# A change to a kernel

A Trainium2 kernel in raw Bass. Each change is traced through the code before it is run; then its result is given, and at the end why.

## The inputs

From the reference program:

~~~python
D_MODEL = 1024
BATCH = 1
SEQ = 256
DEPTH = 1
DEC_BATCH = 8
DEC_SEQ = 8
PAST_LEN = 2048
PAGE_SIZE = 128
D_CONV = D_MODEL // 2
CONV_WIDTH = 31
DN_HEADS = 4
DN_HEAD_DIM = 128
DN_WIDTH = DN_HEADS * DN_HEAD_DIM
SHORT_WIDTH = 4
DELTA_CHUNK = 64
N_EXPERTS = 32
TOP_K = 4
D_FF = D_MODEL
SWIGLU_LIMIT = 7.0
SWIGLU_ALPHA = 1.702
MOE_BLOCK = 128
EPS = 1e-6
D_IN = 2 * D_CONV + 4 * DN_WIDTH + 2 * DN_HEADS + 2 * D_MODEL
kernel_name = "hybrid_conformer_conv_gated_deltanet_moe_step"
_drawn_inputs = setup_inputs
def setup_inputs(seed: int = 0) -> dict:
    key = jax.random.key(seed)
    ks = jax.random.split(key, 32)
    f32 = jnp.float32
    def nrm(k, shape, scale):
        return jax.random.normal(k, shape, f32) * scale
    dt = jnp.exp(jax.random.uniform(ks[12], (DEPTH, DN_HEADS), f32)
                 * (np.log(0.1) - np.log(0.001)) + np.log(0.001))
    dt_bias = dt + jnp.log(-jnp.expm1(-dt))
    return {
        'x_prompt': nrm(ks[0], (BATCH, SEQ, D_MODEL), 1.0),
        'x_sample': nrm(ks[1], (DEC_BATCH, DEC_SEQ, D_MODEL), 1.0),
        'state_conv': nrm(ks[2], (DEPTH, DEC_BATCH, CONV_WIDTH - 1, D_CONV), 0.5),
        'state_short_conv': nrm(ks[3], (DEPTH, DEC_BATCH, SHORT_WIDTH - 1, 3 * DN_WIDTH), 1.0),
        'state_delta': nrm(ks[4], (DEPTH, DEC_BATCH, DN_HEADS, DN_HEAD_DIM, DN_HEAD_DIM), 0.05),
        'norm1_g': 1.0 + nrm(ks[5], (DEPTH, D_MODEL), 0.02),
        'w_in': nrm(ks[6], (DEPTH, D_MODEL, D_IN), D_MODEL ** -0.5),
        'conv_dw_w': nrm(ks[7], (DEPTH, CONV_WIDTH, D_CONV), CONV_WIDTH ** -0.5),
        'conv_dw_b': nrm(ks[8], (DEPTH, D_CONV), 0.02),
        'conv_ln_g': 1.0 + nrm(ks[9], (DEPTH, D_CONV), 0.02),
        'conv_ln_b': nrm(ks[10], (DEPTH, D_CONV), 0.02),
        'w_conv_out': nrm(ks[11], (DEPTH, D_CONV, D_MODEL), D_CONV ** -0.5),
        'short_conv_w': nrm(ks[13], (DEPTH, SHORT_WIDTH, 3 * DN_WIDTH), SHORT_WIDTH ** -0.5),
        'a_log': jnp.log(jax.random.uniform(ks[14], (DEPTH, DN_HEADS), f32, 1.0, 16.0)),
        'dt_bias': dt_bias,
        'delta_norm_g': 1.0 + nrm(ks[15], (DEPTH, DN_HEAD_DIM), 0.02),
        'w_delta_out': nrm(ks[16], (DEPTH, DN_WIDTH, D_MODEL), DN_WIDTH ** -0.5),
        'w_merge_out': nrm(ks[17], (DEPTH, D_MODEL, D_MODEL), D_MODEL ** -0.5),
        'norm2_g': 1.0 + nrm(ks[18], (DEPTH, D_MODEL), 0.02),
        'router_w': nrm(ks[19], (DEPTH, D_MODEL, N_EXPERTS), D_MODEL ** -0.5),
        'router_b': nrm(ks[20], (DEPTH, N_EXPERTS), 0.01),
        'w_gate_up': nrm(ks[21], (DEPTH, N_EXPERTS, D_MODEL, 2 * D_FF), D_MODEL ** -0.5),
        'b_gate_up': nrm(ks[22], (DEPTH, N_EXPERTS, 2 * D_FF), 0.01),
        'w_down': nrm(ks[23], (DEPTH, N_EXPERTS, D_FF, D_MODEL), D_FF ** -0.5),
        'b_down': nrm(ks[24], (DEPTH, N_EXPERTS, D_MODEL), 0.01),
        'final_norm_g': 1.0 + nrm(ks[25], (D_MODEL,), 0.02),
    }
def setup_inputs(seed=0):
    import zlib
    import numpy as np
    out = dict(_drawn_inputs(seed))
    spreads = {}
    factors = {'b_gate_up': 8.0, 'b_down': 8.0, 'final_norm_g': 2.796}
    for name, (base, spread) in spreads.items():
        noise = np.random.default_rng([zlib.crc32(name.encode()), seed]).standard_normal(out[name].shape)
        drawn = base * np.exp(spread * noise) if base else spread * noise
        out[name] = __import__('jax').numpy.asarray(drawn.astype(out[name].dtype))
    for name, factor in factors.items():
        out[name] = (out[name] * factor).astype(out[name].dtype)
    return out
~~~

## The kernel

This version passes the check below. Parts that the changes do not touch are left out, as marked.

~~~python
from contextlib import ExitStack
import numpy as np
import concourse.bass as bass
from concourse import mybir
ALU = mybir.AluOpType
ACT = mybir.ActivationFunctionType
F32 = mybir.dt.float32
I32 = mybir.dt.int32
U32 = mybir.dt.uint32
P = 128
D = 1024
KD = D // P
NP, NSEQ, TS = 256, 8, 8
NS = NSEQ * TS
N = NP + NS
TILES = [(0, 128), (128, 128), (256, 64)]
NT = len(TILES)
CW, SW = 31, 4
CC = 4
QC = 12
H = 4
E = 32
SLOTS = 64
LATE = 32
LATER = (N - SLOTS) // LATE
EPS = 1e-6
# ... lines 27 to 32 stand in the diff
LEVELS = 7
# ... lines 34 to 40 stand in the diff
          ("incl_s", NS), ("same_s", NS), ("seq_s", NSEQ), ("iota", N), ("later", LATER)]
def offsets(fields):
# ... lines 43 to 47 left out
PAR, NPAR = offsets(PARAMS)
CON, NCON = offsets(CONSTS)
# ... lines 50 to 69 left out
class Steps:
    def __init__(self, sem, base=0):
        self.sem, self.base, self.n = sem, base, 0
    def done(self, instruction):
        instruction.then_inc(self.sem, 1)
        self.n += 1
    def wait(self, engine):
        engine.wait_ge(self.sem, self.base + self.n)
def hybrid_step(nc, xT, x_prompt, x_sample, w_main, w_ab, params, consts, conv_state, short_state,
# ... lines 79 to 81 left out
    with ExitStack() as ctx:
        made = {}
        def sem(name):
            if name not in made:
                made[name] = ctx.enter_context(nc.semaphore(name))
            return made[name]
        SIZE = 53200
        arena = ctx.enter_context(nc.sbuf_tensor("arena", [P, SIZE], F32))
        ps = ctx.enter_context(nc.psum_tensor("ps", [P, 8, 512], F32))
        def region(at, *shape):
            n = int(np.prod(shape))
            assert at + n <= SIZE, (at, shape)
            v = arena[:, at:at + n]
            if len(shape) == 1:
                return v
# ... lines 97 to 103 stand in the diff
        def take(*shape):
            r = region(at[0], *shape)
# ... lines 106 to 109 left out
        ident = take(P)
# ... lines 111 to 114 left out
        late_at = at[0]
# ... lines 116 to 122 left out
        bg = take(512)
# ... lines 124 to 134 left out
        def rows(t):
            return slice(0, P) if t < 2 else slice(P - NS, P)
# ... lines 137 to 140 left out
        x_fm = region(4096, KD, N)
        hT = region(6656, KD, N)
# ... lines 143 to 147 left out
        def early(*shape):
            r = region(f[0], *shape)
            f[0] += int(np.prod(shape))
            return r
        qext = early(QC, SEXT)
        qkv = early(QC, N)
        s0 = early(NSEQ * H, P)
# ... lines 155 to 160 stand in the diff
        ab = early(NT, 8)
        gd = early(NT, H)
# ... lines 163 to 172 stand in the diff
        wco = s0.rearrange("p a b -> p (a b)").rearrange("p (k n) -> p k n", k=CC)
        wdo = region(15416, H, D)
# ... lines 175 to 184 left out
        kg, vb, mT, w_sb, vnew = (region(late_at + n * NT * H * P, NT, H, P) for n in range(5))
        w2T = region(late_at + 2 * NT * H * P, H, NS)
        s_p = region(14848, H, P)
# ... lines 188 to 197 stand in the diff
        topi = region(12472, NT, 8).bitcast(U32)
        topf = region(12496, NT, 8)
        hot = region(12520, E)
        mask = region(12640, NT, E)
# ... lines 202 to 204 left out
        yout = region(2048, NT, D)
        def cst(name, rows=P):
            o, w = CON[name]
            return con[0:rows, o:o + w]
# ... lines 209 to 215 stand in the diff
        sc_w = prm("sc_w").rearrange("p (j w) -> p j w", j=QC)
        cext_s = cext[:, :, CPW:].rearrange("p j (s w) -> p j s w", s=NSEQ)
        qext_s = qext[:, :, SPW:].rearrange("p j (s w) -> p j s w", s=NSEQ)
        def seqs(a):
            return a[:, NP:N].rearrange("p (s t) -> p s t", s=NSEQ)
        def heads(b, rows, n):
            return ps[0:rows, b, :].rearrange("p (h n) -> p h n", h=H)[:, :, 0:n]
        def over(a, rows, *shape):
            return a.to_broadcast([rows, *shape])
        def tok(t):
            return slice(TILES[t][0], TILES[t][0] + TILES[t][1])
        block = ctx.enter_context(nc.Block())
        @block.sync
        def _(sp):
            sp.dma_start(x_fm, xT).then_inc(sem("ld_xT"), 16)
            sp.dma_start(wab, w_ab).then_inc(sem("ld_ab"), 16)
            for j in range(RING):
                sp.dma_start(wring[:, j], w_main[j]).then_inc(sem(f"ld_w{j}"), 16)
            with sp.Fori(1, NCH // RING) as i:
                for j in range(RING):
                    sp.wait_ge(sem("u_mm"), i * RING + (j - RING + 1))
                    sp.dma_start(wring[:, j], w_main[bass.ds(i * RING + j, 1)].rearrange(
                        "o p k n -> (o p) k n")).then_inc(sem(f"ld_w{j}"), 16)
            sp.wait_ge(sem("short_done"), 1)
            sp.wait_ge(sem("qext_out"), 16 * (1 + NSEQ))
# ... lines 241 to 250 stand in the diff
                                 .rearrange("o (k p) n -> p (o k) n", p=P)).then_inc(sem(f"ld_gu{p}_{r}"), 16)
            def load_dn(e):
# ... lines 253 to 264 stand in the diff
            def released(e):
                sp.wait_ge(sem("y_mm"), e + 1)
                later = sp.value_load(flags[0:1, bass.ds(e * LATER, 1)], min_val=0, max_val=1)
                with sp.If(later):
# ... lines 269 to 279 left out
            released(E - 2)
            load_dn(E - 1)
            released(E - 1)
# ... lines 283 to 288 stand in the diff
                pool.dma_start(cext_s[:, j, :, 0:CW - 1], conv_state[:, j]).then_inc(sem("ld_hist"), 16)
            for s in range(NSEQ):
                pool.dma_start(qext_s[:, :, s, 0:SW - 1], short_state[:, :, s]).then_inc(sem("ld_hist"), 16)
            pool.dma_start(xs[:, 0:2], x_prompt.rearrange("(t p) n -> p t n", p=P)).then_inc(sem("ld_x"), 16)
            pool.dma_start(xs[0:NS, 2], x_sample).then_inc(sem("ld_x"), 16)
            pool.dma_start(wco, w_conv_out.rearrange("(k p) n -> p k n", p=P)).then_inc(sem("ld_wco"), 16)
            pool.wait_ge(sem("glu"), 2 * CC)
            pool.wait_ge(sem("ld_hist"), 16 * (CC + NSEQ))
            pool.dma_start(conv_p, cext[:, :, CPW - (CW - 1):CPW]).then_inc(sem("cext_out"), 16)
            for j in range(CC):
                pool.dma_start(conv_s[:, j], cext_s[:, j, :, TS:]).then_inc(sem("cext_out"), 16)
            pool.wait_ge(sem("u_evac"), Z0)
            pool.dma_start(short_p, qext[:, :, SPW - (SW - 1):SPW]).then_inc(sem("qext_out"), 16)
# ... lines 302 to 310 stand in the diff
            pool.wait_ge(sem("y_stored"), 32)
            for name, value in FRONT_STORES:
                pool.wait_ge(sem(name), value)
        @block.scalar
        def _(act):
# ... lines 316 to 338 stand in the diff
                    act.activation(sg[:, c], src, ACT.Sigmoid).then_inc(sem("u_evac"), 1)
                elif c < Q0:
                    act.activation(csq[:, c - VAL0], src, ACT.Copy).then_inc(sem("u_evac"), 1)
                elif c < Z0:
                    act.activation(qext[:, c - Q0, SW - 1:SPW], src[:, 0:NP], ACT.Copy)
                    act.activation(qext_s[:, c - Q0, :, SW - 1:], seqs(src), ACT.Copy).then_inc(sem("u_evac"), 1)
                elif c < GA0:
                    act.activation(zs[:, c - Z0], src, ACT.Silu).then_inc(sem("u_evac"), 1)
                elif c < GB0:
# ... lines 348 to 356 stand in the diff
                               bias=prm("ln_b")[:, j:j + 1]).then_inc(sem("c_act"), 1)
            act.wait_ge(sem("short_done"), 1)
# ... lines 359 to 365 stand in the diff
                if t == 0:
                    act.wait_ge(sem("co_done"), 1)
                act.activation(eg[:, :, tok(t)], heads(0, P, n), ACT.Exp).then_inc(sem("eg_ready"), 1)
                act.wait_ge(sem("d_pre"), t + 1)
                act.activation(dT[0:n, :, tok(t)], dT[0:n, :, tok(t)], ACT.Exp).then_inc(sem("d_exp"), 1)
# ... lines 371 to 390 left out
            act.activation(oT[:, :, P:2 * P], heads(7, P, P), ACT.Copy).then_inc(sem("o_copied"), 1)
            act.wait_ge(sem("x_mm"), 1)
            act.wait_ge(sem("w2_read"), 1)
            xv = ps[:, 2, :].rearrange("p (h s a t) -> p h s a t", h=H, s=NSEQ, a=2)
            for h in range(H):
                i = act.activation(oT[:, h, NP:].rearrange("p (s t) -> p s t", s=NSEQ), xv[:, h, :, 1], ACT.Copy)
# ... lines 397 to 403 stand in the diff
                if t:
                    act.wait_ge(sem("x2_ss"), t)
# ... lines 406 to 414 left out
            act.wait_ge(sem("routed"), 1)
# ... lines 416 to 419 left out
            with act.Fori(0, E // 2) as i:
                for p in range(2):
# ... lines 422 to 435 left out
                    later = act.value_load(flags[0:1, bass.ds(e * LATER, 1)], min_val=0, max_val=1)
                    with act.If(later):
                        with act.Fori(0, LATER) as b:
                            f = act.value_load(flags[0:1, bass.ds(e * LATER + b, 1)], min_val=0, max_val=1)
                            with act.If(f):
# ... lines 441 to 445 left out
                                act.activation(actb[0:2 * LATE], tmp[0:2 * LATE], ACT.Sigmoid,
                                               scale=ALPHA).then_inc(sem("late_sig"), 1)
# ... lines 448 to 454 left out
            for t in range(NT):
                n = TILES[t][1]
                act.activation(yout[0:n, t], xs[0:n, t], ACT.Square,
                               accum_out=stat[0:n, t:t + 1]).then_inc(sem("x2_ss"), 1)
# ... lines 459 to 512 stand in the diff
            pe.wait_ge(sem("co_evac"), KD)
            for t in range(NT):
                n = TILES[t][1]
                incl = cst("incl") if t < 2 else cst("incl_s", NS)
# ... lines 517 to 616 left out
            for h in range(H):
# ... lines 618 to 620 left out
                for c in range(2):
                    i = pe.matmul(ps[:, 6 + c, :], kg[0:NS, 2, h],
# ... lines 623 to 631 stand in the diff
                if m >= 4:
                    pe.wait_ge(sem("do_evac"), m - 3)
                elif m >= 2:
                    pe.wait_ge(sem("s_s_done"), H)
                for h in range(H):
                    i = pe.matmul(ps[:, 4 + m % 4, 0:N], wdo[:, h, m * P:(m + 1) * P], oT[:, h],
# ... lines 638 to 649 stand in the diff
                if k >= 2:
                    pe.wait_ge(sem("h2_evac"), k - 1)
                for t in range(NT):
                    n = TILES[t][1]
# ... lines 654 to 660 stand in the diff
                                  start=(k == 0), stop=(k == KD - 1))
            i.then_inc(sem("router_mm"), 1)
            pe.wait_ge(sem("gates_ready"), NT)
# ... lines 664 to 680 stand in the diff
                    pe.matmul(ps[0:TILES[t][1], banks[t][c], :], gmT[0:E, tok(t)],
                              bdn[0:E, c * 512:(c + 1) * 512], start=True, stop=True).then_inc(sem("bd_mm"), 1)
            def gather(slots, ready, done, i):
# ... lines 684 to 725 left out
            pe.wait_ge(sem("routed"), 1)
            pe.wait_ge(sem("ld_bg"), 16)
# ... lines 728 to 731 left out
            with pe.Fori(0, E // 2) as i:
                for p in range(2):
# ... lines 734 to 756 left out
                    later = pe.value_load(flags[0:1, bass.ds(e * LATER, 1)], min_val=0, max_val=1)
# ... lines 758 to 786 left out
        def _(dve):
            step = Steps(sem("vector_step"))
            def link(instruction):
                step.done(instruction)
                step.wait(dve)
            tt, ts, stt, cp = dve.tensor_tensor, dve.tensor_scalar, dve.scalar_tensor_tensor, dve.tensor_copy
            def root(y, v, temp, count):
                dve.wait_ge(sem("root_out"), count)
                link(dve.reciprocal(y, y))
# ... lines 796 to 804 stand in the diff
            root(rb_y, rb, rb_t, 1)
# ... lines 806 to 822 stand in the diff
                dve.wait_ge(sem("u_evac"), VAL0 + j + 1)
                tt(cext[:, j, CW - 1:CPW], csq[:, j, 0:NP], sg[:, j, 0:NP], ALU.mult).then_inc(sem("glu"), 1)
                tt(cext_s[:, j, :, CW - 1:], seqs(csq[:, j]), seqs(sg[:, j]), ALU.mult).then_inc(sem("glu"), 1)
            dve.wait_ge(sem("glu"), 2 * CC)
            for j in range(CC):
                ts(cacc[:, j, 0:NP], cext[:, j, 0:NP], dw_w[:, j, 0:1], prm("dw_b")[:, j:j + 1],
                   ALU.mult, ALU.add).then_inc(sem("conv_step"), 1)
                ts(seqs(cacc[:, j]), cext_s[:, j, :, 0:TS], dw_w[:, j, 0:1], prm("dw_b")[:, j:j + 1],
                   ALU.mult, ALU.add).then_inc(sem("conv_step"), 1)
            with dve.Fori(1, CW) as w:
                for j in range(CC):
                    dve.wait_ge(sem("conv_step"), 2 * CC * w + (2 * j + 1 - 2 * CC))
                    stt(out=cacc[:, j, 0:NP], in0=cext[:, j, bass.ds(w, NP)], scalar=dw_w[:, j, bass.ds(w, 1)],
                        in1=cacc[:, j, 0:NP], op0=ALU.mult, op1=ALU.add).then_inc(sem("conv_step"), 1)
# ... lines 837 to 880 stand in the diff
            for t in range(NT):
                n = TILES[t][1]
                dve.wait_ge(sem("prep_mm"), t + 1)
                tt(kbT[:, :, tok(t)], heads(1, P, n), kT[:, :, tok(t)], ALU.mult).then_inc(sem("kb1"), 1)
                step.done(cp(sm[0:n, t], ps[0:n, 2, 0:8]))
                tt(vbT[:, :, tok(t)], heads(1, P, n), vT[:, :, tok(t)], ALU.mult).then_inc(sem("kb_ready"), 1)
# ... lines 887 to 959 left out
            for h in range(H):
# ... lines 961 to 967 left out
                for c in range(2):
                    i = tt(s0v[:, h, 4 * c:4 * c + 4], s0v[:, h, 4 * c:4 * c + 4],
                           ps[:, 6 + c, :].rearrange("p (s n) -> p s n", s=4), ALU.add)
                    if c == 0:
                        step.done(i)
                i.then_inc(sem("s_s_done"), 1)
            dve.wait_ge(sem("o_mm"), 3)
# ... lines 975 to 985 stand in the diff
                tt(mixed[:, m], mixed[:, m], rb, ALU.add).then_inc(sem("do_evac"), 1)
                dve.wait_ge(sem("do_evac"), m + 1)
# ... lines 988 to 991 left out
                    dve.wait_ge(sem("m_mm"), 2 * t + c + 1)
# ... lines 993 to 995 left out
            ts(stat, stat, 1.0 / D, EPS, ALU.mult, ALU.add).then_inc(sem("root_in"), 1)
            root(stat_y, stat, stat_t, 5)
            for t in range(NT):
                n = TILES[t][1]
                ts(h2_of(t), xs[0:n, t], stat_y[0:n, t:t + 1], None, ALU.mult).then_inc(sem("h2_ready"), 1)
# ... lines 1001 to 1016 stand in the diff
                cp(topf[r, t], topi[r, t]).then_inc(sem("top_ready"), 1)
            dve.wait_ge(sem("top_ready"), NT)
            for t in range(NT):
                r = rows(t)
# ... lines 1021 to 1034 left out
            for t in range(NT):
                r = rows(t)
                step.done(stt(out=pos[r, t, 0:E], in0=ps[r, 4, t * E:(t + 1) * E], scalar=1.0, in1=mask[r, t],
                              op0=ALU.add, op1=ALU.mult))
            step.wait(dve)
            for t in range(NT):
                r = rows(t)
# ... lines 1042 to 1048 stand in the diff
                n = TILES[t][1]
                for c in range(2):
# ... lines 1051 to 1055 left out
            dve.memset(stat, 0.0).then_inc(sem("routed"), 1)
# ... lines 1057 to 1067 left out
            def move_x(out, slots, mm, ready, i):
                dve.wait_ge(mm, i)
                src = ps[:, 3, 0:8 * slots].rearrange("p (j c s) -> p j c s", j=4, c=2)
# ... lines 1071 to 1084 left out
            def add(t, mm, done, i):
# ... lines 1086 to 1090 left out
            dve.wait_ge(sem("routed"), 1)
            blocks = dve.alloc_register("dve_blocks")
            dve.reg_mov(blocks, 0)
            first = lambda r: iota[r, 0:SLOTS]
# ... lines 1095 to 1097 left out
            with dve.Fori(0, E // 2) as i:
                for p in range(2):
# ... lines 1100 to 1112 left out
                    later = dve.value_load(flags[0:1, bass.ds(e * LATER, 1)], min_val=0, max_val=1)
# ... lines 1114 to 1132 left out
            dve.wait_ge(sem("ld_bg"), 32)
            dve.wait_ge(sem("x2_ss"), 2 * NT)
            ts(stat, stat, 1.0 / D, EPS, ALU.mult, ALU.add).then_inc(sem("root_in"), 1)
# ... lines 1136 to 1146 left out
OUTS = [("y_prompt", (NP, D)), ("y_sample", (NS, D)), ("conv_p", (P, CC, CW - 1)),
        ("short_p", (P, QC, SW - 1)), ("delta_p", (H, P, P)), ("conv_s", (P, CC, NSEQ, CW - 1)),
        ("short_s", (P, QC, NSEQ, SW - 1)), ("delta_s", (NSEQ, H, P, P))]
def lay_out(i):
# ... lines 1151 to 1154 left out
    cut = np.cumsum([0, dc, dc, qk, dn, H, H, D, D])
    val, gate, qkv, z, a, b, ga, gb = (w_in[:, s:t] for s, t in zip(cut, cut[1:]))
    main = np.concatenate([gate, val, qkv, z, ga, gb], axis=1)
    par = {"g1": chunks(i["norm1_g"][0]), "g2": chunks(i["norm2_g"][0]),
# ... lines 1159 to 1176 left out
def kernel(**inputs):
# ... lines 1178 to 1191 left out
    y_p, y_s, conv_p, short_p, delta_p, conv_s, short_s, delta_s = (r[f"out_{name}"] for name, _ in OUTS)
    def rows(a, lead):
        a = a.reshape(P, a.shape[1], lead, a.shape[-1])
        return np.ascontiguousarray(a.transpose(2, 3, 1, 0).reshape(1, lead, a.shape[-1], -1))
# ... lines 1196 to 1198 left out
~~~

## The check

Each version is built for the chip and then run in the instruction-level simulator with its race detector on. The run must end, and the outputs must be finite and agree with the reference within bounds. A version can fail by a data race, a semaphore race, a deadlock, NaN or inf, wrong values, a read of memory that it has not written, or a refusal by the build. The simulator fills memory that was never written with NaN and refuses most reads of bytes that still belong to an earlier tile.

## Change 1, to the kernel above

~~~diff
--- before.py
+++ after.py
@@ -27,6 +27,7 @@
 LIMIT, ALPHA = 7.0, 1.702
 GATE0, VAL0, Q0, K0, V0, Z0, GA0, GB0, NCH = 0, 4, 8, 12, 16, 20, 24, 32, 40
 RING = 4
+MEAN_AT = NCH - 3 * RING
 CPW, CSW = CW - 1 + NP, CW - 1 + TS
 SPW, SSW = SW - 1 + NP, SW - 1 + TS
 CEXT, SEXT = CPW + NSEQ * CSW, SPW + NSEQ * SSW
@@ -34,7 +35,7 @@
 SAMPLE_LEVELS = 3
 Q_SCALE = P ** -0.5
 COMBINE_BANKS = [(6, 7), (4, 5), (6, 7)]
-FRONT_STORES = [("cext_out", 16 * (1 + CC)), ("qext_out", 16 * (1 + NSEQ)), ("s_out", 32)]
+FRONT_STORES = [("cext_out", 16 * (1 + CC)), ("qext_out", 16 * (1 + NSEQ)), ("s_p_out", 16), ("s_s_out", 16)]
 PARAMS = [("g1", KD), ("g2", KD), ("dw_w", CC * CW), ("dw_b", CC), ("ln_g", CC), ("ln_b", CC),
           ("sc_w", QC * SW), ("dn_g", 1), ("a_log", H), ("dt_bias", H), ("router_b", E)]
 CONSTS = [("ident", P), ("ones", P), ("incl", P), ("before", P), ("levels", LEVELS * P),
@@ -97,7 +98,7 @@
             names = "abcd"[:len(shape)]
             return v.rearrange(f"p ({' '.join(names)}) -> p {' '.join(names)}",
                                **{m: s for m, s in zip(names[1:], shape[1:])})
-        gu = [region(0, KD, 2 * D), region(KD * 2 * D, KD, 2 * D)]
+        gu = [region(KD * 2 * D, KD, 2 * D), region(0, KD, 2 * D)]
         dn = region(2 * KD * 2 * D, KD, D)
         base = 2 * KD * 2 * D + KD * D
         at = [base]
@@ -155,6 +156,7 @@
         sgA, sgB = early(KD, N), early(KD, N)
         zs = early(H, N)
         mixed = early(KD, N)
+        unit = early(P)
         con = early(NCON)
         par = early(NPAR)
         wab = early(KD, 8)
@@ -163,10 +165,7 @@
         beta = early(NT, H)
         t1, t2 = early(NT, H), early(NT, H)
         rb, rb_y, rb_t = early(N), early(N), early(N)
-        qk_y = region(6656, KD, N)
-        qk_t = region(late_at, KD, N)
-        on_y = region(8960, H, N)
-        on_t = region(0, H, N)
+        head_ss, head_y, head_t = early(NT, 2 * H), early(NT, 2 * H), early(NT, 2 * H)
         sm = early(NT, 8)
         ekl = early(NT, H)
         assert f[0] <= base, f[0]
@@ -188,10 +187,12 @@
         oT = region(1280, H, N)
         osq = region(7680, H, N)
         vm = region(10240, NSEQ, P)
-        wm = region(0, KD, D)
-        h2T = region(8192, KD, N)
-        rw = region(10752, KD, E)
-        bdn = region(11008, D)
+        wm = [region(2560 + k * D, D) for k in range(5)] + [region(11776 + k * D, D) for k in range(3)]
+        h2T = region(0, KD, N)
+        rw = region(14848, KD, E)
+        late_ones, late_before = region(15104, P), region(15232, P)
+        late_later, late_bias = region(15360, LATER), region(15368, E)
+        bdn = region(10240, D)
         gmT = region(12032, N)
         logit = region(12352, NT, E)
         top = region(12448, NT, 8)
@@ -209,7 +210,7 @@
         def prm(name):
             o, w = PAR[name]
             return par[:, o:o + w]
-        ones, before, cid = cst("ones"), cst("before"), cst("ident")
+        ones, cid = cst("ones"), cst("ident")
         levels = cst("levels").rearrange("p (l n) -> p l n", l=LEVELS)
         qT, kT, vT = qkv[:, 0:H], qkv[:, H:2 * H], qkv[:, 2 * H:3 * H]
         dw_w = prm("dw_w").rearrange("p (j w) -> p j w", j=CC)
@@ -241,10 +242,18 @@
             sp.dma_start(wdo, w_delta_out.rearrange("(k p) n -> p k n", p=P)).then_inc(sem("ld_wdo"), 16)
             sp.wait_ge(sem("co_mm"), KD)
             sp.dma_start(s0, state_delta.rearrange("s h k v -> k (s h) v")).then_inc(sem("ld_s0"), 16)
-            sp.wait_ge(sem("do_mm"), KD)
-            sp.dma_start(wm, w_merge_out.rearrange("(k p) n -> p k n", p=P)).then_inc(sem("ld_wm"), 16)
+            sp.wait_ge(sem("o_done"), 1)
+            sp.wait_ge(sem("s_p_out"), 16)
+            w_merge = w_merge_out.rearrange("(k p) n -> p k n", p=P)
+            sp.dma_start(region(2560, 5, D), w_merge[:, 0:5]).then_inc(sem("ld_wm"), 16)
+            sp.dma_start(region(11776, 3, D), w_merge[:, 5:8]).then_inc(sem("ld_wm"), 16)
             sp.dma_start(rw, router_w.rearrange("(k p) n -> p k n", p=P)).then_inc(sem("ld_rw"), 16)
             sp.dma_start(bdn[0:E], b_down).then_inc(sem("ld_rw"), 16)
+            for out, name in ((late_ones, "ones"), (late_before, "before"), (late_later, "later")):
+                o, w = CON[name]
+                sp.dma_start(out, consts[:, o:o + w]).then_inc(sem("ld_rw"), 16)
+            sp.dma_start(late_bias, params[:, PAR["router_b"][0]:PAR["router_b"][0] + E]).then_inc(sem("ld_rw"), 16)
+            sp.dma_start(bg, b_gate_up).then_inc(sem("ld_bg"), 16)
             def load_gu(e, p):
                 for r in range(KD // 2):
                     sp.dma_start(gu[p][:, 2 * r:2 * r + 2], w_gate_up[bass.ds(e, 1), 2 * r * P:2 * (r + 1) * P, :]
@@ -253,12 +262,13 @@
                 for r in range(2):
                     sp.dma_start(dn[:, 4 * r:4 * r + 4], w_down[bass.ds(e, 1), 4 * r * P:4 * (r + 1) * P, :]
                                  .rearrange("o (k p) n -> p (o k) n", p=P)).then_inc(sem(f"ld_dn{r}"), 16)
-            sp.wait_ge(sem("routed"), 1)
+            sp.wait_ge(sem("do_evac"), KD)
             for name, value in FRONT_STORES:
                 sp.wait_ge(sem(name), value)
-            sp.dma_start(bg, b_gate_up).then_inc(sem("ld_bg"), 16)
             load_gu(0, 0)
+            sp.wait_ge(sem("m_mm"), 2 * NT)
             load_dn(0)
+            sp.wait_ge(sem("routed"), 1)
             load_gu(1, 1)
             blocks = sp.alloc_register("sp_blocks")
             sp.reg_mov(blocks, 0)
@@ -283,6 +293,7 @@
             sp.dma_start(fg, final_g.rearrange("(o n) -> o n", o=1).to_broadcast([P, D])).then_inc(sem("ld_bg"), 16)
         @block.gpsimd
         def _(pool):
+            pool.memset(unit, 1.0).then_inc(sem("unit_ready"), 1)
             pool.memset(cext[:, :, 0:CW - 1], 0.0).then_inc(sem("zeros"), 1)
             pool.memset(qext[:, :, 0:SW - 1], 0.0).then_inc(sem("zeros"), 1)
             for j in range(CC):
@@ -302,9 +313,9 @@
             for s in range(NSEQ):
                 pool.dma_start(short_s[:, :, s], qext_s[:, :, s, TS:]).then_inc(sem("qext_out"), 16)
             pool.wait_ge(sem("s_p_done"), 2)
-            pool.dma_start(delta_p.rearrange("h k v -> k h v"), s_p).then_inc(sem("s_out"), 16)
+            pool.dma_start(delta_p.rearrange("h k v -> k h v"), s_p).then_inc(sem("s_p_out"), 16)
             pool.wait_ge(sem("s_s_done"), H)
-            pool.dma_start(delta_s.rearrange("s h k v -> k (s h) v"), s0).then_inc(sem("s_out"), 16)
+            pool.dma_start(delta_s.rearrange("s h k v -> k (s h) v"), s0).then_inc(sem("s_s_out"), 16)
             pool.wait_ge(sem("y_out"), NT)
             pool.dma_start(y_prompt.rearrange("(t p) n -> p t n", p=P), yout[:, 0:2]).then_inc(sem("y_stored"), 16)
             pool.dma_start(y_sample, yout[0:NS, 2]).then_inc(sem("y_stored"), 16)
@@ -316,23 +327,16 @@
             def root(y, v, count):
                 act.wait_ge(sem("root_in"), count)
                 act.activation(y, v, ACT.Sqrt).then_inc(sem("root_out"), 1)
+            act.dma_start(par, params).then_inc(sem("ld_par"), 16)
             act.dma_start(con, consts).then_inc(sem("ld_con"), 16)
-            act.dma_start(par, params).then_inc(sem("ld_con"), 16)
             act.dma_start(ident, consts[:, CON["ident"][0]:CON["ident"][0] + P]).then_inc(sem("ld_con"), 16)
             act.dma_start(iota, consts[:, CON["iota"][0]:CON["iota"][0] + N]).then_inc(sem("ld_con"), 16)
             act.wait_ge(sem("ld_xT"), 16)
             for k in range(KD):
                 act.activation(mixed[:, k], x_fm[:, k], ACT.Square).then_inc(sem("x_squared"), 1)
-            act.wait_ge(sem("ld_con"), 64)
-            act.activation(prm("a_log"), prm("a_log"), ACT.Exp).then_inc(sem("decay_act"), 1)
             root(rb_y, rb, 1)
-            act.wait_ge(sem("sp_in"), 1)
-            act.activation(t2, t2, ACT.Exp, scale=-1.0).then_inc(sem("decay_act"), 1)
-            act.wait_ge(sem("sp_in"), 2)
-            act.activation(t2, t2, ACT.Ln).then_inc(sem("decay_act"), 1)
-            act.activation(beta, ab[:, :, H:2 * H], ACT.Sigmoid).then_inc(sem("decay_act"), 1)
             act.wait_ge(sem("x_norm_mm"), 1)
-            for c in range(NCH):
+            def evacuate(c):
                 act.wait_ge(sem("u_mm"), c + 1)
                 src = ps[:, c % 4, 0:N]
                 if c < VAL0:
@@ -348,9 +352,15 @@
                     act.activation(sgA[:, c - GA0], src, ACT.Sigmoid).then_inc(sem("u_evac"), 1)
                 else:
                     act.activation(sgB[:, c - GB0], src, ACT.Sigmoid).then_inc(sem("u_evac"), 1)
+            for c in range(MEAN_AT + 1):
+                evacuate(c)
             act.wait_ge(sem("c_centred"), 1)
             act.activation(csq, cacc, ACT.Square).then_inc(sem("c_squared"), 1)
+            for c in range(MEAN_AT + 1, MEAN_AT + RING):
+                evacuate(c)
             root(rb_y, rb, 2)
+            for c in range(MEAN_AT + RING, MEAN_AT + 2 * RING):
+                evacuate(c)
             act.wait_ge(sem("c_normed"), 1)
             for j in range(CC):
                 act.activation(cacc[:, j], cacc[:, j], ACT.Silu, scale=prm("ln_g")[:, j:j + 1],
@@ -359,7 +369,16 @@
             act.activation(qkv, qkv, ACT.Silu).then_inc(sem("qkv_act"), 1)
             act.wait_ge(sem("qkv_act"), 1)
             act.activation(x_fm, qkv[:, 0:2 * H], ACT.Square).then_inc(sem("qkv_act"), 1)
-            root(qk_y, x_fm, 3)
+            act.wait_ge(sem("ld_par"), 16)
+            act.activation(prm("a_log"), prm("a_log"), ACT.Exp).then_inc(sem("decay_act"), 1)
+            root(head_y, head_ss, 3)
+            act.wait_ge(sem("sp_in"), 1)
+            act.activation(t2, t2, ACT.Exp, scale=-1.0).then_inc(sem("decay_act"), 1)
+            act.wait_ge(sem("sp_in"), 2)
+            act.activation(t2, t2, ACT.Ln).then_inc(sem("decay_act"), 1)
+            act.activation(beta, ab[:, :, H:2 * H], ACT.Sigmoid).then_inc(sem("decay_act"), 1)
+            for c in range(MEAN_AT + 2 * RING, NCH):
+                evacuate(c)
             for t in range(NT):
                 n = TILES[t][1]
                 act.wait_ge(sem("prep_mm"), t + 1)
@@ -397,7 +416,7 @@
                 i.then_inc(sem("o_copied"), 1)
             act.wait_ge(sem("o_done"), 1)
             act.activation(osq, oT, ACT.Square).then_inc(sem("o_squared"), 1)
-            root(on_y, osq, 4)
+            root(head_y, head_ss, 4)
             act.wait_ge(sem("x2_done"), 2 * NT)
             for t in range(NT):
                 n = TILES[t][1]
@@ -459,54 +478,84 @@
             root(stat_y, stat, 6)
         @block.tensor
         def _(pe):
-            pe.wait_ge(sem("ld_con"), 64)
+            def head_squares(count, squares, bank, done):
+                for t in range(NT):
+                    for h in range(count):
+                        c = 2 * H * t + h
+                        i = pe.matmul(ps[0:TILES[t][1], bank, c:c + 1], squares[:, h, tok(t)], ones[:, 0:1],
+                                      start=True, stop=True)
+                i.then_inc(done, 1)
+            def spread_heads(first, end, done):
+                for h in range(first, end):
+                    for t in range(NT):
+                        n = TILES[t][1]
+                        i = pe.matmul(ps[:, h, tok(t)], over(head_y[0:n, t, h:h + 1], n, P), cid[0:n, 0:n],
+                                      start=True, stop=True)
+                i.then_inc(done, 1)
+            pe.wait_ge(sem("unit_ready"), 1)
             for k in range(KD):
                 pe.wait_ge(sem("x_squared"), k + 1)
-                i = pe.matmul(ps[:, 4, 0:N], ones, mixed[:, k], start=(k == 0), stop=(k == KD - 1))
+                i = pe.matmul(ps[:, 4, 0:N], unit, mixed[:, k], start=(k == 0), stop=(k == KD - 1))
             i.then_inc(sem("x_norm_mm"), 1)
-            pe.wait_ge(sem("h_ready"), KD)
-            pe.wait_ge(sem("ld_ab"), 16)
-            for t in range(NT):
-                n = TILES[t][1]
+            def project(j, first=False):
                 for k in range(KD):
-                    i = pe.matmul(ps[0:n, 5, 8 * t:8 * t + 8], hT[:, k, tok(t)], wab[:, k],
-                                  start=(k == 0), stop=(k == KD - 1))
-            i.then_inc(sem("ab_mm"), 1)
-            def project(j):
-                for k in range(KD):
+                    if first:
+                        pe.wait_ge(sem("h_ready"), k + 1)
                     i = pe.matmul(ps[:, j, 0:N], wring[:, j, k], hT[:, k], start=(k == 0), stop=(k == KD - 1))
                 i.then_inc(sem("u_mm"), 1)
+            def project_ring(c):
+                for j in range(RING):
+                    pe.wait_ge(sem(f"ld_w{j}"), 16 * (c // RING) + 16)
+                    pe.wait_ge(sem("u_evac"), c + (j - RING + 1))
+                    project(j)
             for j in range(RING):
                 pe.wait_ge(sem(f"ld_w{j}"), 16)
-                project(j)
-            with pe.Fori(1, NCH // RING) as i:
+                project(j, first=(j == 0))
+            with pe.Fori(1, MEAN_AT // RING) as i:
                 for j in range(RING):
                     pe.wait_ge(sem(f"ld_w{j}"), 16 * i + 16)
                     pe.wait_ge(sem("u_evac"), RING * i + (j - RING + 1))
                     project(j)
-            pe.wait_ge(sem("u_evac"), NCH)
+            pe.wait_ge(sem("ld_con"), 48)
             pe.wait_ge(sem("conv_step"), 2 * CC * CW)
             for j in range(CC):
                 i = pe.matmul(ps[:, 4, 0:N], ones, cacc[:, j], start=(j == 0), stop=(j == CC - 1))
             i.then_inc(sem("c_sum_mm"), 1)
+            project_ring(MEAN_AT)
             pe.wait_ge(sem("c_squared"), 1)
             for j in range(CC):
                 i = pe.matmul(ps[:, 5, 0:N], ones, csq[:, j], start=(j == 0), stop=(j == CC - 1))
             i.then_inc(sem("c_sum_mm"), 1)
+            project_ring(MEAN_AT + RING)
             pe.wait_ge(sem("c_act"), CC)
             pe.wait_ge(sem("ld_wco"), 16)
             for m in range(KD):
-                if m >= 4:
+                if m < 4:
+                    pe.wait_ge(sem("u_evac"), MEAN_AT + RING + m + 1)
+                else:
                     pe.wait_ge(sem("co_evac"), m - 3)
                 for k in range(CC):
                     i = pe.matmul(ps[:, m % 4, 0:N], wco[:, k, m * P:(m + 1) * P], cacc[:, k],
                                   start=(k == 0), stop=(k == CC - 1))
                 i.then_inc(sem("co_mm"), 1)
             pe.wait_ge(sem("qkv_act"), 2)
-            for c in range(2 * H):
-                if c >= 2:
-                    pe.wait_ge(sem("qk_ss"), c - 1)
-                pe.matmul(ps[:, 4 + c % 2, 0:N], ones, x_fm[:, c], start=True, stop=True).then_inc(sem("qk_mm"), 1)
+            head_squares(2 * H, x_fm, 4, sem("qk_mm"))
+            pe.wait_ge(sem("ld_ab"), 16)
+            for t in range(NT):
+                n = TILES[t][1]
+                for k in range(KD):
+                    i = pe.matmul(ps[0:n, 5, 8 * t:8 * t + 8], hT[:, k, tok(t)], wab[:, k],
+                                  start=(k == 0), stop=(k == KD - 1))
+            i.then_inc(sem("ab_mm"), 1)
+            for j in range(RING):
+                pe.wait_ge(sem(f"ld_w{j}"), 16 * (NCH // RING))
+                pe.wait_ge(sem("co_evac"), KD - RING + j + 1)
+                project(j)
+            pe.wait_ge(sem("head_root"), 1)
+            pe.wait_ge(sem("u_evac"), NCH)
+            pe.wait_ge(sem("g_ready"), 1)
+            spread_heads(0, H, sem("qk_mm"))
+            spread_heads(H, 2 * H, sem("qk_mm"))
             pe.wait_ge(sem("qk_norm"), 2)
             pe.wait_ge(sem("g_ready"), 1)
             pe.wait_ge(sem("decay_act"), 4)
@@ -623,9 +672,9 @@
                                   vm[0:NS, 4 * c:4 * c + 4].rearrange("p s n -> p (s n)"), start=True, stop=True)
                 i.then_inc(sem("vm_mm"), 1)
             pe.wait_ge(sem("o_squared"), 1)
-            for h in range(H):
-                i = pe.matmul(ps[:, h, 0:N], ones, osq[:, h], start=True, stop=True)
-            i.then_inc(sem("on_mm"), 1)
+            head_squares(H, osq, 0, sem("on_mm"))
+            pe.wait_ge(sem("head_root"), 2)
+            spread_heads(0, H, sem("on_mm"))
             pe.wait_ge(sem("og_ready"), 1)
             pe.wait_ge(sem("ld_wdo"), 16)
             for m in range(KD):
@@ -638,12 +687,12 @@
                                   start=(h == 0), stop=(h == H - 1))
                 i.then_inc(sem("do_mm"), 1)
             pe.wait_ge(sem("do_evac"), KD)
-            pe.wait_ge(sem("ld_wm"), 16)
+            pe.wait_ge(sem("ld_wm"), 32)
             for t in range(NT):
                 for c in range(2):
                     for k in range(KD):
                         i = pe.matmul(ps[0:TILES[t][1], 2 * t + c, :], mixed[:, k, tok(t)],
-                                      wm[:, k, c * 512:(c + 1) * 512], start=(k == 0), stop=(k == KD - 1))
+                                      wm[k][:, c * 512:(c + 1) * 512], start=(k == 0), stop=(k == KD - 1))
                     i.then_inc(sem("m_mm"), 1)
             pe.wait_ge(sem("h2_ready"), NT)
             for k in range(KD):
@@ -654,7 +703,7 @@
                     i = pe.transpose(ps[:, 6 + k % 2, tok(t)], h2_of(t)[:, k * P:(k + 1) * P], ident[rows(t), rows(t)])
                 i.then_inc(sem("h2_mm"), 1)
             pe.wait_ge(sem("h2_evac"), KD)
-            pe.wait_ge(sem("ld_rw"), 32)
+            pe.wait_ge(sem("ld_rw"), 96)
             for t in range(NT):
                 for k in range(KD):
                     i = pe.matmul(ps[rows(t), 5, t * E:(t + 1) * E], h2T[:, k, tok(t)], rw[:, k],
@@ -664,17 +713,17 @@
             for t in range(NT):
                 n = TILES[t][1]
                 for u in range(t):
-                    pe.matmul(ps[rows(t), 4, t * E:(t + 1) * E], ones[:, 0:n], mask[:, u], start=(u == 0), stop=False)
-                pe.matmul(ps[rows(t), 4, t * E:(t + 1) * E], before[rows(t), rows(t)], mask[rows(t), t],
+                    pe.matmul(ps[rows(t), 4, t * E:(t + 1) * E], late_ones[:, 0:n], mask[:, u], start=(u == 0), stop=False)
+                pe.matmul(ps[rows(t), 4, t * E:(t + 1) * E], late_before[rows(t), rows(t)], mask[rows(t), t],
                           start=(t == 0), stop=True)
             for t in range(NT):
-                i = pe.matmul(ps[:, 4, NT * E:(NT + 1) * E], ones[rows(t)], mask[rows(t), t],
+                i = pe.matmul(ps[:, 4, NT * E:(NT + 1) * E], late_ones[rows(t)], mask[rows(t), t],
                               start=(t == 0), stop=(t == NT - 1))
             for t in range(NT):
                 i = pe.transpose(ps[0:E, 3, tok(t)], gates[rows(t), t, 0:E], ident[rows(t), rows(t)])
             i.then_inc(sem("router_mm"), 1)
             pe.wait_ge(sem("gmT_ready"), 1)
-            pe.wait_ge(sem("ld_rw"), 32)
+            pe.wait_ge(sem("ld_rw"), 96)
             banks = [(6, 7), (0, 1), (2, 5)]
             for t in range(NT):
                 for c in range(2):
@@ -796,9 +845,17 @@
                 link(tt(temp, y, y, ALU.mult))
                 link(stt(out=temp, in0=temp, scalar=-0.5, in1=v, op0=ALU.mult, op1=ALU.mult))
                 link(stt(out=y, in0=temp, scalar=1.5, in1=y, op0=ALU.add, op1=ALU.mult))
+            def head_sums(n, bank, scale):
+                for r, t in ((P, slice(0, 2)), (NS, slice(2, 3))):
+                    src = ps[0:r, bank, 2 * H * t.start:2 * H * t.stop].rearrange("p (t n) -> p t n", n=2 * H)
+                    i = ts(head_ss[0:r, t, 0:n], src[:, :, 0:n], scale, EPS, ALU.mult, ALU.add)
+                    if r == P:
+                        step.done(i)
+                i.then_inc(sem("root_in"), 1)
             step.done(dve.memset(ab, 0.0))
+            step.done(dve.memset(head_ss, 1.0))
             step.wait(dve)
-            dve.wait_ge(sem("ld_con"), 64)
+            dve.wait_ge(sem("ld_par"), 16)
             link(cp(g2, prm("g2")))
             dve.wait_ge(sem("x_norm_mm"), 1)
             ts(rb, ps[:, 4, 0:N], 1.0 / D, EPS, ALU.mult, ALU.add).then_inc(sem("root_in"), 1)
@@ -806,17 +863,6 @@
             for k in range(KD):
                 stt(out=hT[:, k], in0=x_fm[:, k], scalar=prm("g1")[:, k:k + 1], in1=rb_y,
                     op0=ALU.mult, op1=ALU.mult).then_inc(sem("h_ready"), 1)
-            dve.wait_ge(sem("ab_mm"), 1)
-            step.done(cp(ab[:, 0:2], ps[:, 5, 0:16].rearrange("p (t n) -> p t n", t=2)))
-            link(cp(ab[0:NS, 2], ps[0:NS, 5, 16:24]))
-            link(tt(t1, ab[:, :, 0:H], over(prm("dt_bias").unsqueeze(1), P, NT, H), ALU.add))
-            stt(out=t2, in0=t1, scalar=-1.0, in1=t1, op0=ALU.mult, op1=ALU.max).then_inc(sem("sp_in"), 1)
-            dve.wait_ge(sem("decay_act"), 2)
-            ts(t2, t2, 1.0, None, ALU.add).then_inc(sem("sp_in"), 1)
-            dve.wait_ge(sem("decay_act"), 3)
-            link(stt(out=t1, in0=t1, scalar=0.0, in1=t2, op0=ALU.max, op1=ALU.add))
-            stt(out=gd, in0=t1, scalar=-1.0, in1=over(prm("a_log").unsqueeze(1), P, NT, H),
-                op0=ALU.mult, op1=ALU.mult).then_inc(sem("g_ready"), 1)
             dve.wait_ge(sem("zeros"), 2)
             dve.wait_ge(sem("ld_hist"), 16 * (CC + NSEQ))
             for j in range(CC):
@@ -837,44 +883,58 @@
                     dve.wait_ge(sem("conv_step"), 2 * CC * w + (2 * j + 2 - 2 * CC))
                     stt(out=seqs(cacc[:, j]), in0=cext_s[:, j, :, bass.ds(w, TS)], scalar=dw_w[:, j, bass.ds(w, 1)],
                         in1=seqs(cacc[:, j]), op0=ALU.mult, op1=ALU.add).then_inc(sem("conv_step"), 1)
-            dve.wait_ge(sem("u_evac"), Z0)
-            for c in range(QC):
-                step.done(ts(qkv[:, c, 0:NP], qext[:, c, 0:NP], sc_w[:, c, 0:1], None, ALU.mult))
-                step.done(ts(seqs(qkv[:, c]), qext_s[:, c, :, 0:TS], sc_w[:, c, 0:1], None, ALU.mult))
-            step.wait(dve)
-            for w in range(1, SW):
+            def short_tap(w):
                 for c in range(QC):
-                    step.done(stt(out=qkv[:, c, 0:NP], in0=qext[:, c, w:w + NP], scalar=sc_w[:, c, w:w + 1],
-                                  in1=qkv[:, c, 0:NP], op0=ALU.mult, op1=ALU.add))
-                    i = stt(out=seqs(qkv[:, c]), in0=qext_s[:, c, :, w:w + TS], scalar=sc_w[:, c, w:w + 1],
-                            in1=seqs(qkv[:, c]), op0=ALU.mult, op1=ALU.add)
+                    if w == 0:
+                        step.done(ts(qkv[:, c, 0:NP], qext[:, c, 0:NP], sc_w[:, c, 0:1], None, ALU.mult))
+                        i = ts(seqs(qkv[:, c]), qext_s[:, c, :, 0:TS], sc_w[:, c, 0:1], None, ALU.mult)
+                    else:
+                        step.done(stt(out=qkv[:, c, 0:NP], in0=qext[:, c, w:w + NP], scalar=sc_w[:, c, w:w + 1],
+                                      in1=qkv[:, c, 0:NP], op0=ALU.mult, op1=ALU.add))
+                        i = stt(out=seqs(qkv[:, c]), in0=qext_s[:, c, :, w:w + TS], scalar=sc_w[:, c, w:w + 1],
+                                in1=seqs(qkv[:, c]), op0=ALU.mult, op1=ALU.add)
                     if w == SW - 1 and c == QC - 1:
                         i.then_inc(sem("short_done"), 1)
                     else:
                         step.done(i)
-                if w < SW - 1:
-                    step.wait(dve)
+            dve.wait_ge(sem("u_evac"), Z0)
+            short_tap(0)
             dve.wait_ge(sem("c_sum_mm"), 1)
             link(ts(rb, ps[:, 4, 0:N], 1.0 / (CC * P), None, ALU.mult))
             tt(cacc, cacc, over(rb.unsqueeze(1), P, CC, N), ALU.subtract).then_inc(sem("c_centred"), 1)
+            for w in range(1, SW - 1):
+                step.wait(dve)
+                short_tap(w)
             dve.wait_ge(sem("c_sum_mm"), 2)
             dve.wait_ge(sem("c_centred"), 1)
             ts(rb, ps[:, 5, 0:N], 1.0 / (CC * P), EPS, ALU.mult, ALU.add).then_inc(sem("root_in"), 1)
             root(rb_y, rb, rb_t, 2)
             tt(cacc, cacc, over(rb_y.unsqueeze(1), P, CC, N), ALU.mult).then_inc(sem("c_normed"), 1)
+            step.wait(dve)
+            short_tap(SW - 1)
             for m in range(KD):
                 dve.wait_ge(sem("co_mm"), m + 1)
                 tt(mixed[:, m], ps[:, m % 4, 0:N], sgA[:, m], ALU.mult).then_inc(sem("co_evac"), 1)
             dve.wait_ge(sem("qkv_act"), 1)
-            for c in range(2 * H):
-                dve.wait_ge(sem("qk_mm"), c + 1)
-                ts(x_fm[:, c], ps[:, 4 + c % 2, 0:N], EPS, None, ALU.add).then_inc(sem("qk_ss"), 1)
-            dve.wait_ge(sem("qk_ss"), 2 * H)
-            dve.memset(rb, 0.0).then_inc(sem("root_in"), 1)
-            root(qk_y, x_fm, qk_t, 3)
+            dve.wait_ge(sem("qk_mm"), 1)
+            head_sums(2 * H, 4, 1.0)
+            root(head_y, head_ss, head_t, 3)
+            dve.memset(rb, 0.0).then_inc(sem("head_root"), 1)
+            dve.wait_ge(sem("ab_mm"), 1)
+            step.done(cp(ab[:, 0:2], ps[:, 5, 0:16].rearrange("p (t n) -> p t n", t=2)))
+            link(cp(ab[0:NS, 2], ps[0:NS, 5, 16:24]))
+            link(tt(t1, ab[:, :, 0:H], over(prm("dt_bias").unsqueeze(1), P, NT, H), ALU.add))
+            stt(out=t2, in0=t1, scalar=-1.0, in1=t1, op0=ALU.mult, op1=ALU.max).then_inc(sem("sp_in"), 1)
+            dve.wait_ge(sem("decay_act"), 2)
+            ts(t2, t2, 1.0, None, ALU.add).then_inc(sem("sp_in"), 1)
+            dve.wait_ge(sem("decay_act"), 3)
+            link(stt(out=t1, in0=t1, scalar=0.0, in1=t2, op0=ALU.max, op1=ALU.add))
+            stt(out=gd, in0=t1, scalar=-1.0, in1=over(prm("a_log").unsqueeze(1), P, NT, H),
+                op0=ALU.mult, op1=ALU.mult).then_inc(sem("g_ready"), 1)
             for a in range(2):
+                dve.wait_ge(sem("qk_mm"), a + 2)
                 stt(out=qkv[:, a * H:(a + 1) * H], in0=qkv[:, a * H:(a + 1) * H], scalar=(Q_SCALE, 1.0)[a],
-                    in1=qk_y[:, a * H:(a + 1) * H], op0=ALU.mult, op1=ALU.mult).then_inc(sem("qk_norm"), 1)
+                    in1=ps[:, a * H:(a + 1) * H, 0:N], op0=ALU.mult, op1=ALU.mult).then_inc(sem("qk_norm"), 1)
             dve.wait_ge(sem("qk_norm"), 2)
             dve.wait_ge(sem("cext_out"), 16 * (1 + CC))
             dve.memset(stat, 0.0).then_inc(sem("co_done"), 1)
@@ -975,11 +1035,13 @@
             dve.wait_ge(sem("o_copied"), 2 + H)
             tt(oT[:, :, NP:], oT[:, :, NP:], heads(5, P, NS), ALU.add).then_inc(sem("o_done"), 1)
             dve.wait_ge(sem("on_mm"), 1)
-            ts(osq, ps[:, 0:H, 0:N], 1.0 / P, EPS, ALU.mult, ALU.add).then_inc(sem("root_in"), 1)
-            root(on_y, osq, on_t, 4)
+            head_sums(H, 0, 1.0 / P)
+            root(head_y, head_ss, head_t, 4)
+            dve.memset(rb, 0.0).then_inc(sem("head_root"), 1)
             dve.wait_ge(sem("o_done"), 1)
-            link(tt(oT, oT, on_y, ALU.mult))
-            stt(out=oT, in0=oT, scalar=prm("dn_g"), in1=zs, op0=ALU.mult, op1=ALU.mult).then_inc(sem("og_ready"), 1)
+            link(stt(out=oT, in0=oT, scalar=prm("dn_g"), in1=zs, op0=ALU.mult, op1=ALU.mult))
+            dve.wait_ge(sem("on_mm"), 2)
+            tt(oT, oT, ps[:, 0:H, 0:N], ALU.mult).then_inc(sem("og_ready"), 1)
             for m in range(KD):
                 dve.wait_ge(sem("do_mm"), m + 1)
                 link(tt(rb, ps[:, 4 + m % 4, 0:N], sgB[:, m], ALU.mult))
@@ -1001,16 +1063,17 @@
             for k in range(KD):
                 dve.wait_ge(sem("h2_mm"), k + 1)
                 ts(h2T[:, k], ps[:, 6 + k % 2, 0:N], g2[:, k:k + 1], None, ALU.mult).then_inc(sem("h2_evac"), 1)
-            dve.wait_ge(sem("ld_con"), 64)
+            dve.wait_ge(sem("ld_con"), 48)
             step.done(dve.memset(pos, -1.0))
             step.done(dve.memset(mask, 0.0))
             step.done(dve.memset(gates, 0.0))
             step.done(dve.memset(gT, 0.0))
             link(dve.memset(ysb, 0.0))
             dve.wait_ge(sem("router_mm"), 1)
+            dve.wait_ge(sem("ld_rw"), 96)
             for t in range(NT):
                 r = rows(t)
-                link(tt(logit[r, t], ps[r, 5, t * E:(t + 1) * E], prm("router_b")[r], ALU.add))
+                link(tt(logit[r, t], ps[r, 5, t * E:(t + 1) * E], late_bias[r], ALU.add))
                 link(dve.max(top[r, t], logit[r, t]))
                 step.done(dve.max_index(topi[r, t], top[r, t], logit[r, t]))
                 link(ts(rsm[r, t:t + 1], top[r, t, 0:1], -1.0, None, ALU.mult))
@@ -1042,7 +1105,7 @@
                 step.done(ts(pos[r, t, 0:E], pos[r, t, 0:E], -1.0, None, ALU.add))
             fl3 = flags[0:1].rearrange("p (e b) -> p e b", b=LATER)
             link(tt(fl3, over(ps[0:1, 4, NT * E:(NT + 1) * E].unsqueeze(2), 1, E, LATER),
-                    over(cst("later", 1).unsqueeze(1), 1, E, LATER), ALU.is_gt))
+                    over(late_later[0:1].unsqueeze(1), 1, E, LATER), ALU.is_gt))
             cp(gmT[0:E], ps[0:E, 3, 0:N]).then_inc(sem("gmT_ready"), 1)
             banks = [(6, 7), (0, 1), (2, 5)]
             for t in range(NT):
~~~

### Trace

1. Hunks in order.
- `MEAN_AT` = 40 − 12 = 28; `s_out` is split into `s_p_out` and `s_s_out`.
- `gu[0]` moves to words 16384–32768, `gu[1]` to 0–16384; new `unit`, `head_ss/y/t`.
- `wm` becomes 2560–7680 plus 11776–14848; `h2T` 0–2560; `rw` 14848; `late_*` 15104–15400; `bdn` 10240–11264.
- SP: merge and router loads start after `o_done`; `load_gu(0,0)` after `do_evac`; `load_dn(0)` after `m_mm`.
- Pool: memset of `unit`. ACT: `ld_par`, evacuations interleaved, decay chain moved.
- PE: `head_squares` (bank 4, later 0), `spread_heads` (banks 0–7, later 0–3), ring split, `ab` matmul moved.
- DVE: `head_sums`, short taps spread out, norms read from PSUM, `late_*` reads.

2. Load counts. `ld_con`: three DMAs, 48, waited as 48. `ld_wm`: two, 32. `ld_rw`: `rw`, `bdn`, three constants, `late_bias` give six, 96. All are full totals. PE waits `ld_con` 48 before its first use of `ones`; DVE reads of `con` in the delta section follow PE semaphores issued after that wait.

3. Ring. Chunks 0–3 are static, `Fori(1, 7)` covers 4–27 (i=6, j=3 waits `u_evac` 24, `ld_w3` 112). `project_ring(28)` waits `ld_w` 128, `u_evac` 25..28; `project_ring(32)` waits 144 and 29..32. The last ring waits 160 and `co_evac` 5..8, the last readers of banks 0–3. Conv-out m<4 waits `u_evac` 33..36, chunks 32–35, which free banks 0–3. Counts agree.

4. Deadlock? ACT evacuates 0–28, then waits `c_centred`. PE emits `c_sum_mm` 1 before chunk 28, and DVE needs only `u_evac` 20 and that sum. Chunks 28–31 need evacuations ≤27. `c_squared` precedes evacuation 29; root 2 needs `c_sum_mm` 2, which PE reaches next. `wco` was loaded by Pool at the start. Later: `qkv_act` 2 → `qk_mm` 1 → `root_in` 3 → root 3; `sp_in` needs `ab_mm`, which PE emits after `qk_mm` 1 with no further wait on ACT; chunks 36–39 wait on `co_evac` and `ld_w` 160. PE then waits `u_evac` 40 and `g_ready`, both reachable. No cycle.

5. Early PSUM banks. Bank 4: x-norm read by DVE precedes `conv_step`; the mean read precedes `c_normed` → `c_act` → `head_squares`. Bank 5: variance read precedes `root_in` 2, ahead of the `ab` matmuls through the same chain. `head_squares` writes 24 single columns with `start=True, stop=True`; the Trainium skill (PSUM — Partial Sum Buffer) states that the first-matmul flag clears bits and not data, so earlier columns survive. The `ab` groups run one after another, each complete. `spread_heads` into banks 0–3 follows `u_evac` 40; bank 4 follows `head_root` 1, bank 5 follows `g_ready`, which is linked after both `cp(ab…)`. Banks 6–7 have no earlier user in the printed lines.

6. `head_sums`. Source columns 0:16 and 16:24; with n=4 only columns 8t..8t+3 are read, exactly those written by `c = 2*H*t + h`. `head_ss` is preset to 1.0, so rows 64–127 of tile 2 stay finite under the whole-tile Sqrt; at the second call columns 4–7 still hold the first call's sums. Is the first `ts`, which only does `step.done`, ordered before ACT's read gated by the second's `root_in`? Both are DVE instructions in a FIFO queue, and ACT waits on the later one's completion. Whether the detector takes that as covering the earlier one the Trainium skill does not say; `short_done` and `o_copied` rely on the same shape, so this remains a small risk.

7. Values. `over(head_y[0:n,t,h:h+1], n, P)` as the stationary operand times `cid` yields out[p, tok] = head_y[tok, h], the per-token factor on all partitions. No printed rule forbids or allows a zero-step stationary operand, so a refusal stays possible. Each DVE `stt`/`tt` has one PSUM input.

8. `rb` around `dve.memset(rb, 0.0).then_inc(sem("head_root"), 1)`. First instance: last readers are root 2's linked ops. Second instance: the next write, `link(tt(rb, ps[:, 4 + m % 4…` waits `do_mm` ← `og_ready`, after PE waited `head_root` 2. Ordered. The variance write into `rb` has `dve.wait_ge(sem("c_centred"), 1)`.

9. Short taps. `short_tap(0)` is followed by a `link`; each later tap has `step.wait(dve)`. ACT's Square into `csq` follows `c_centred`, after `glu` 8. `x_fm` overwritten by Square: its DVE readers precede `h_ready`, long before. `hT` (6656–9216) is now read until chunk 39; `qk_y` no longer overlays it, and the delta section starts after `qk_norm`, which follows those matmuls by `qk_mm`.

10. `wdo` at 15416 and `late_bias` ending 15368 + 32 = 15400: disjoint. SP loads `wdo` after `short_done` and `qext_out`. `s0` overlays `wco` after `co_mm` 8, unchanged.

11. Loads after `o_done` and `s_p_out`. `oT` is 1280–2560, `osq` 7680–8960, both outside `wm`. `rw` overwrites `s_p` (14848–15360), covered by `s_p_out`. `bdn` overwrites `vm` (10240–11264), read by the `vm_mm` matmuls. Is `o_done` after them? The DVE loop on h consumes banks 6–7 and increments `s_s_done` before the `o_done` instruction; its waits on `vm_mm` stand in omitted lines, and reading the banks requires them. Which delta buffers sit in 2560–7680 and 11776–14848 is omitted. `bg` is taken after `late_at`, where `kg, vb, mT, w_sb, vnew` lie; its offset and the `ld_bg` wait value are omitted. All printed PE readers of these precede `o_done`. Pool's `delta_s` store reads `s0`, an `early` buffer whose start is omitted.

12. `wm[5..7]` 11776–14848 overlaps `gmT`, `logit`, `top`, `topi`, `topf`, `hot`, `mask`. Those are first written after `h2_mm`, which follows `m_mm` 6 through `x2_done` and `h2_ready`. Closed. `h2T` 0–2560 overlaps `oT`, whose last readers are the `do_mm` matmuls, earlier in the same chain.

13. `load_gu(0,0)` into 16384–32768 after `do_evac` 8 and the four store counts. What is still live? `mixed` is read by the merge matmuls. With CEXT unneeded, SEXT = 259 + 8·11 = 347: `qext` 4164, `qkv` 3840, `s0` 4096, `sgA/sgB` 5120, `zs` 1280 give 18500 words before `mixed`. `wdo` (15416–19512) is loaded once `qext` is released, which suggests `qext` starts near 15416; then `mixed` lies near 33916–36476, inside `dn` (32768–40960). That matches `sp.wait_ge(sem("m_mm"), 2 * NT)` before `load_dn(0)`. `qkv`, `s0`, `sgB`, `wdo` are dead by `do_evac` 8 and `s_s_out`. The start `f[0]` is omitted, so this is an inference.

14. `load_dn(0)` also overwrites `con`, `par`, `rb`. Later printed uses go through `late_*`, `g2`, `ident`, `iota`. `rb` was last read at `do_evac`. `gu[1]` overwrites `h2T`, `rw`, `bdn`, `mask` only after `routed`, as the former `gu[0]` did. `early` grows by 128 + 72 words.

15. Output norm. `head_squares` into bank 0 follows `o_squared`, as the removed matmul did. `spread_heads` rewrites bank 0 after `head_root` 2, behind `head_sums`. The `dn_g` multiply rewrites `oT` after ACT's Square read: `on_mm` 1 follows `o_squared`. The do matmuls wait `og_ready`.

16. Weighing. No printed line yields a certain fault. Possible ones, in order met: refusal of the broadcast stationary operand, then a race from the earlier SP loads onto buffers with omitted addresses. The riskiest new access is `load_gu(0, 0)` and `load_dn(0)` over the early buffers, closed by the `do_evac`, `FRONT_STORES` and `m_mm` waits. The version is expected to pass.

Verdict before the run: it passes the check (chance of passing: 66 in 100).

### Result

The version passed the check.

## Why change 1 passed

A near version deadlocked:

~~~text
DeadlockException: Deadlock detected!
simulate(): machine quiescent with 28 timeline(s) still parked — deadlock:
  core 0 I-109: parked on SemWait { wait: SyncWait { sync_type: semaphore, id: 112, ant_name: Some("o_done"), wait_mode: sem_ge_imm, wait_value: Some(1), wait_reg: None }, receive_overhead_ns: 0 }
  core 0 I-1213: parked on SemWait { wait: SyncWait { sync_type: semaphore, id: 208, ant_name: Some("head_root"), wait_mode: sem_ge_imm, wait_value: Some(1), wait_reg: None }, receive_overhead_ns: 12 }
[cut]
~~~

From that version to this one:

~~~diff
--- before.py
+++ after.py
@@ -372,4 +372,5 @@
             act.wait_ge(sem("ld_par"), 16)
             act.activation(prm("a_log"), prm("a_log"), ACT.Exp).then_inc(sem("decay_act"), 1)
+            root(head_y, head_ss, 3)
             act.wait_ge(sem("sp_in"), 1)
             act.activation(t2, t2, ACT.Exp, scale=-1.0).then_inc(sem("decay_act"), 1)
@@ -379,5 +380,4 @@
             for c in range(MEAN_AT + 2 * RING, NCH):
                 evacuate(c)
-            root(head_y, head_ss, 3)
             for t in range(NT):
                 n = TILES[t][1]
~~~

The tightest point is the order of ACT's and DVE's instruction streams once the `ab` matmuls and the decay chain have moved behind the q/k norm. DVE runs `head_sums(2 * H, 4, 1.0)`, then `root(head_y, head_ss, head_t, 3)`, which stops at `dve.wait_ge(sem("root_out"), count)` with count 3. It increments `sp_in` only after that. ACT therefore has to issue `root(head_y, head_ss, 3)` before `act.wait_ge(sem("sp_in"), 1)`, and this version does so, directly after the `a_log` Exp.

The near version placed that root after the decay chain and after evacuations 36–39. ACT waits for `sp_in` 1, and DVE waits for `root_out` 3, which only ACT's later Sqrt gives. This is a cycle on every schedule. The message shows two timelines downstream of it. I-1213 is parked on `head_root` 1, which matches `pe.wait_ge(sem("head_root"), 1)`; DVE's `memset(rb, 0.0)` increments that semaphore only after its root. I-109 is parked on `o_done` 1, likely SP's new wait ahead of the `wm` loads. The printed part of the message does not name the ACT–DVE pair; it comes from the code.

The rule comes from the code: each engine stops at a wait until it is met, so neither of two engines may wait for an increment that the other gives only behind a wait on something the first gives later. On a chip the near version would likely hang (not run).

The trace in hindsight. Steps 6 and 11 each hold a false statement, and neither changes the verdict. Step 6 says `o_copied` has the same shape as the two `ts` in `head_sums`, but `i.then_inc(sem("o_copied"), 1)` stands inside the loop on `h` and DVE waits for `2 + H`, so each printed copy signals for itself; of the two named, only `short_done` has that shape. Step 11 calls the `ld_bg` wait value omitted, but `pe.wait_ge(sem("ld_bg"), 16)` and `dve.wait_ge(sem("ld_bg"), 32)` are printed. Step 4 decided it by finding no cycle. It names `root_in` 3 → root 3 and `ab_mm` as a need of `sp_in`, but leaves out that `sp_in` also follows DVE's wait on `root_out` 3 and never states that ACT's root must precede its `sp_in` wait, which is the order the near version broke. The counts hold on recount: 48, 32, 96, `ld_w` 112/128/144/160, SEXT 347 and 18500 words.

Steps 5, 11, 13 and 15 rested partly on left-out lines, and step 13 guessed where `qext` starts. The pass settles three doubts for the build and the simulator only: the broadcast stationary operand in step 7, the first `ts` covered by the second's `root_in` in step 6, and the early SP loads in steps 11 and 13.

To carry over. When a change moves blocks inside two engines' streams that hand semaphores back and forth (`root_in`/`root_out`, `sp_in`/`decay_act`), write both streams side by side. Check that neither engine waits for an increment that the other gives only behind a wait on something the first gives later.
